# A change to a kernel

A Trainium2 kernel in raw Bass. Each change is traced through the code before it is run; then its result is given, and at the end why.

## The inputs

From the reference program:

~~~python
D_MODEL = 1024
BATCH = 1
SEQ = 256
DEPTH = 1
CHUNK = 64
D_RNN = 1280
H_RNN = 16
RNN_BLOCK = D_RNN // H_RNN
CONV_A = 4
LRU_C = 8.0
H_ATT = 16
HEAD_DIM = 64
D_ATT = H_ATT * HEAD_DIM
Q_BLOCK = 128
D_FF = 3 * D_MODEL
CONV_F = 3
N_BRANCH = 2
D_IN = 2 * D_RNN + 3 * D_ATT + H_ATT + N_BRANCH * D_MODEL
RMS_EPS = 1e-6
DEPTH_2 = 2
N_MIXERS = 2
N_A_LAYERS = (DEPTH_2 + 1) // 2
N_B_LAYERS = DEPTH_2 // 2
HGRN_EXPAND = 128
HGRN_HEADS = D_MODEL // HGRN_EXPAND
HGRN_FDIM = HGRN_HEADS * HGRN_EXPAND
HGRN_IDIM = D_MODEL // HGRN_HEADS
HGRN_CHUNK = 64
ATTN_HEADS = 8
ATTN_HEAD_DIM = D_MODEL // ATTN_HEADS
MOBA_BLOCK = 256
MOBA_TOPK = 3
MOBA_QCHUNK = 32
REL_BUCKETS = 32
REL_MAX_DISTANCE = 1024
D_FF_2 = -(-(8 * D_MODEL) // (3 * 256)) * 256
_drawn_inputs = setup_inputs
def setup_inputs(seed=0):
    out = dict(first_inputs(seed))
    for name, value in second_inputs(seed + 1).items():
        if name != "x":
            out[name + "_2"] = value
    return out
def setup_inputs(seed=0):
    import zlib
    import numpy as np
    out = dict(_drawn_inputs(seed))
    spreads = {}
    factors = {'b_rg_a': 8.0,
     'b_rg_x': 8.0,
     'b_merge': 8.0,
     'conv_f_b': 5.976,
     'norm_mix_2': 6.742,
     'norm_ffn_2': 4.567,
     'hgrn_lb_logits_2': 8.0,
     'hgrn_out_norm_2': 8.0,
     'final_norm_2': 2.832}
    for name, (base, spread) in spreads.items():
        noise = np.random.default_rng([zlib.crc32(name.encode()), seed]).standard_normal(out[name].shape)
        drawn = base * np.exp(spread * noise) if base else spread * noise
        out[name] = __import__('jax').numpy.asarray(drawn.astype(out[name].dtype))
    for name, factor in factors.items():
        out[name] = (out[name] * factor).astype(out[name].dtype)
    return out
~~~

## The kernel

This version passes the check below. Parts that the changes do not touch are left out, as marked.

~~~python
from contextlib import ExitStack
import concourse.bass as bass
from concourse import mybir
F32 = mybir.dt.float32
F32R = mybir.dt.float32r
I32 = mybir.dt.int32
ACT = mybir.ActivationFunctionType
ALU = mybir.AluOpType
AX = mybir.AxisListType
P = 128
S = 256
D = 1024
C = D // P
D_RNN = 1280
R = D_RNN // P
RNN_BLOCK = 80
H_FOX, DH_FOX = 16, 64
H_MOBA, DH_MOBA = 8, 128
BUCKETS = 32
F1 = 3 * D // P
F2 = 2816 // P
EPS = 1e-6
LRU_C = 8.0
NEG = -1.0e30
TINY = 1.0e-18
BLK = 8
# ... lines 27 to 33 stand in the diff
          ("up2", 2 * F2, 2 * F2), ("down2", 24, C)]
PART, TILE = {}, {}
_p = _t = 0
for _name, _parts, _tiles in PHASES:
# ... lines 38 to 45 stand in the diff
                  ("fconv_b", 2 * F1), ("norm_mix", 2 * C), ("norm_ffn", 2 * C), ("lb", 2 * C), ("out_norm", C),
                  ("final", C), ("b_forget", 1)]:
    COLS[_name] = NCOL
    NCOL += _n
EXT = 3 * P
LEVELS, TAKEN = 8, 6
UNITS = 82
def build(nc, stream, par_d, x_d, wf_d, table_d, onehot_d, ident_d, mask_d, lmask_d, out_d):
    scr = nc.dram_tensor("bias_rows", [H_MOBA, P, EXT], F32, kind="Internal")
    row = nc.dram_tensor("bias_row", [H_MOBA, EXT], F32, kind="Internal")
    with ExitStack() as ctx:
        def sb(name, shape, dt=F32):
            return ctx.enter_context(nc.sbuf_tensor(name, shape, dt))
        def sem(name):
            return ctx.enter_context(nc.semaphore(name))
        raw = sb("raw", [P, RING, BLK * P])
        w_hi = sb("w_hi", [P, RING, BLK * P], F32R)
        w_lo = sb("w_lo", [P, RING, BLK * P], F32R)
        h_two = sb("h_two", [P, C, 2, S], F32R)
        u_two = sb("u_two", [P, F1, 2, S], F32R)
        F = sb("work", [P, UNITS, S])
        par = sb("par", [P, NCOL])
        der = sb("derived", [P, 67])
        ident = sb("ident", [P, P])
        mask = sb("mask", [P, EXT])
        ones = sb("ones", [P, P])
        wf = sb("wf", [P, C * H_FOX])
        att_s = sb("att_s", [P, 2, EXT])
        att_pt = sb("att_pt", [P, 2, EXT])
        stat_s = sb("att_stat", [P, 2, 8])
        ncum = sb("ncum", [H_FOX, S])
        cum_t = sb("cum_t", [P, 2, H_FOX])
        bank = [ctx.enter_context(nc.psum_tensor(f"bank{i}", [P, 512], F32)) for i in range(8)]
# ... lines 79 to 81 left out
        u_hi, u_lo = u_two[:, :, 0, :], u_two[:, :, 1, :]
# ... lines 83 to 93 left out
        WF_TWO = u_two[:, 2 * R + 2, :, :].rearrange("p z t -> p (z t)")[:, 0:3 * C * H_FOX].rearrange(
            "p (c z f) -> p c z f", c=C, z=3)
        CUM_ROW = [KZ[0][DH_FOX:DH_FOX + 1, :, :], KZ[1][0:1, :, :]]
        SGA, SGB = F[:, 44:52, :], F[:, 52:60, :]
        RG, IG, ASQ = F[:, 60:70, :], F[:, 70:80, :], att_pt[:, :, 0:S]
        PRA, PRB = F[:, 70:78, :], F[:, 28:36, :]
        LOW = F[:, 27:31, :]
        UB, YB, GB, PB, GR = F[:, 0:4, :], F[:, 4:8, :], F[:, 8:10, :], F[:, 10:12, :], F[:, 0:2, :]
# ... lines 102 to 130 left out
        H_REV, RSTD_REV = u_two[:, 2 * C:3 * C, :, 0:P], F[:, 51, 0:P]
        h_turned, rstd_turned = sem("h_turned"), sem("rstd_turned")
# ... lines 133 to 136 left out
        def col(name, c=0):
            return par[:, COLS[name] + c:COLS[name] + c + 1]
# ... lines 139 to 144 left out
        landed = [sem(f"part_landed{i}") for i in range(RING)]
        hi_ready, lo_ready = sem("hi_ready"), sem("lo_ready")
        part_done, evacuated = sem("part_done"), sem("evacuated")
        x_in = [sem(f"x_half_in{i}") for i in range(2)]
        par_in, gain_in, wf_in, tab_in, cst_in, x_back, lm_in, bias_in = (
            sem(n) for n in ("par_in", "first_gain_in", "wf_in", "table_in", "const_in", "x_back", "lmask_in", "bias_in"))
        row_out, ext_out, out_done = sem("bias_row_out"), sem("bias_rows_out"), sem("out_done")
        ones_ready = sem("ones_ready")
        sq_ready, stat_done, ms_log, rstd_ready = (
            sem(n) for n in ("square_ready", "stat_done", "mean_square_log", "rstd_ready"))
        ht_ready, hh_ready, hl_ready, x_ready = sem("h_ready"), sem("h_hi_ready"), sem("h_lo_ready"), sem("x_ready")
        post_t = sem("post_scaled")
        ext_mm, ext_ready = sem("bias_rows_made"), sem("bias_rows_ready")
        act_step, dve_step, pool_step = sem("act_step"), sem("dve_step"), sem("pool_step")
        der_ready, sp_ln, lb_exp = sem("derived_ready"), sem("softplus_ln"), sem("lb_exp")
        f_mm, f_ln, cum_ready, cumt_mm, cumt_ready, k_zero, cum_rows, qz_one = (
            sem(n) for n in ("f_mm", "f_ln", "cum_ready", "cum_t_mm", "cum_t_ready", "keys_zeroed", "cum_rows_in",
                             "queries_all_one"))
        tap_done, taps_done, xch_ready, xcl_ready = (
            sem(n) for n in ("tap_done", "taps_done", "xc_hi_ready", "xc_lo_ready"))
        gates_evac, ix_done, tanh_done, decay_done, gain_done, root_done, scan_done, ya_done, yah, yal = (
            sem(n) for n in ("gates_evac", "ix_done", "tanh_done", "decay_done", "gain_done", "root_done",
                             "scan_done", "ya_done", "ya_hi_ready", "ya_lo_ready"))
        s_mm, s_evac, mx_done, negmax, exp_done, rsum_done, p_ready, pt_mm, pt_copied, pv_mm, y_hi, y_lo = (
            sem(n) for n in ("scores_mm", "scores_evac", "max_done", "negmax_ready", "exp_done", "rsum_ready",
                             "probs_ready", "probs_t_mm", "probs_t_copied", "pv_mm", "y_hi_ready", "y_lo_ready"))
        merged, mh, ml = sem("merged"), sem("merged_hi"), sem("merged_lo")
        pair_free, gate_ready, uh_ready, ul_ready = (
            sem(n) for n in ("pair_free", "gate_ready", "u_hi_ready", "u_lo_ready"))
        f_ready, k_ready, logf_ready, hcum_ready = sem("f_ready"), sem("k_ready"), sem("logf_ready"), sem("hcum_ready")
        pd_zero, one_row = sem("pd_zeroed"), sem("ones_row_ready")
        arg_ready, dec_ready, x_up, lev_mm, lev_sel, px_copied = (
            sem(n) for n in ("level_args", "level_decay", "level_queries", "level_mm", "level_taken", "cross_copied"))
        logk_ready, ck_ready, pair_keys = sem("log_keys"), sem("keys_in_logs"), sem("neighbour_keys")
        o_mm, o_sq, o_sum, o_gated = sem("o_mm"), sem("o_squared"), sem("o_squares_added"), sem("o_gated")
        bias_masked = sem("bias_masked")
        acc_ready, col_log, col_ready = sem("squares_summed"), sem("column_log"), sem("column_rstd")
        u_conv, f_raw, q_ready, og_ready = sem("conv_tap_ready"), sem("forget_sigmoid"), sem("q_ready"), sem("og_ready")
        oh_hi, oh_lo = sem("o_hi_ready"), sem("o_lo_ready")
        tap_step, col_mm, ga_normed = sem("tap_step"), sem("column_mm"), sem("ga_normed")
        last_sq, pair_sum, xc_tap = sem("last_square"), sem("squares_paired"), sem("xc_tap_ready")
        wf_split, f_normed, sg_ready, ht_pool, fin_scaled = (
            sem(n) for n in ("wf_split", "f_normed", "merge_gate_ready", "result_by_pool", "result_scaled"))
# ... lines 188 to 193 stand in the diff
        class Chain:
            def __init__(self, eng, s):
                self.eng, self.s, self.n = eng, s, 0
            def wait(self, ins):
                ins.then_inc(self.s, 1)
                self.n += 1
                self.eng.wait_ge(self.s, self.n)
        NORMS = {n: i for i, n in enumerate(["mix", "post", "ffn", "post2", "n0", "o", "f0", "n1", "f1", "final"])}
        X_SRC = {"ffn": (x_ready, 0), "n0": (x_ready, C), "f0": (x_ready, 2 * C), "n1": (evacuated, TILE["down1"]),
                 "f1": (evacuated, TILE["mo"]), "final": (evacuated, TILE["down2"])}
# ... lines 204 to 209 left out
        PA_PARTS = [range((R * t - 1) // BLK + 1 if t else 0, (R * t + R - 1) // BLK + 1) for t in range(C)]
# ... lines 211 to 218 left out
        H_COUNT = {n: 8 * i for i, n in enumerate(["mix", "ffn", "n0", "f0", "n1", "f1"])}
        @block.sync
        def _(sp):
            sp.dma_start(par[:, 0:C], par_d[:, 0:C]).then_inc(gain_in, 16)
            for n in range(RING):
                if n < 2:
                    half = slice(n * C // 2, (n + 1) * C // 2)
# ... lines 226 to 229 left out
            loops = (PARTS - RING) // RING
            def load(i, c):
                sp.wait_ge(lo_ready, lin(i, RING, c) - RING + 1)
                src = (stream[bass.ds(lin(i, RING, c), 1), :, :].rearrange("o p f -> p (o f)")
                       if not isinstance(i, int) else stream[c])
                sp.dma_start(raw[:, c % RING, :], src).then_inc(landed[c % RING], 16)
            with sp.Fori(1, 1 + loops) as i:
                for c in range(RING):
                    load(i, c)
            for c in range(RING * (1 + loops), PARTS):
                load(0, c)
        @block.scalar
        def _(act):
            A = nc.scalar.activation
            def hi(i, m, c):
                if isinstance(i, int) and c >= PARTS:
                    return
                slot = c % RING
                act.wait_ge(landed[slot], lin(i, 16 * m // RING, 16 * (c // RING + 1)))
                A(w_hi[:, slot, :], raw[:, slot, :], ACT.Copy).then_inc(hi_ready, 1)
            def multiplied(c, i=0, m=0):
                act.wait_ge(part_done, lin(i, m, c + 1))
# ... lines 252 to 255 left out
            def rms(norm, columns=False):
                act.wait_ge(stat_done, NORMS[norm] + 1)
                eps = der[:, D_EPS:D_EPS + 1]
                A(RSTD, bank[4][:, 0:S], ACT.Ln, scale=1.0 / D, bias=eps).then_inc(ms_log, 1)
                act.wait_ge(ms_log, NORMS[norm] + 1)
                A(RSTD, RSTD, ACT.Exp, scale=-0.5).then_inc(rstd_ready, 1)
                if columns:
                    A(RCOL, bank[4][:, S:S + 2], ACT.Ln, scale=1.0 / D, bias=eps).then_inc(col_log, 1)
# ... lines 264 to 267 left out
            def split(norm, c):
# ... lines 269 to 272 left out
                A(h_hi[:, c, :], X[:, c, :], ACT.Copy, scale=col(NEXT[norm], GAIN0[norm] + c)).then_inc(hh_ready, 1)
# ... lines 274 to 278 left out
            for c in range(C):
                split("mix", c)
                if c % 4 == 3:
                    hi(0, 0, c // 4)
            for c in range(C):
                A(SQ[:, c, :], X[:, c, :], ACT.Square).then_inc(sq_ready, 1)
                if c % 4 == 3:
                    hi(0, 0, 2 + c // 4)
            for t in range(2):
                multiplied(PART["xa"] + t)
                hi(0, 0, PART["xa"] + t + HI_AHEAD)
# ... lines 290 to 295 left out
            for p in range(R // 2):
                pair = (2 * p, 2 * p + 1)
                for t in pair:
                    if t >= 2:
                        multiplied(PART["xa"] + t)
                        hi(0, 0, PART["xa"] + t + HI_AHEAD)
                for t in pair:
                    act.wait_ge(evacuated, TILE["xa"] + t + 1)
                    A(XC[:, t, :], XA[:, t, :], ACT.Identity, scale=col("conv_w", 3 * R + t),
                      bias=col("conv_b", t)).then_inc(xc_tap, 1)
# ... lines 306 to 310 left out
            def exponentials():
                act.wait_ge(f_normed, 1)
                A(e_lam, lam, ACT.Abs).then_inc(act_step, 1)
                A(z, z, ACT.Identity, bias=par[0:H_FOX, COLS["b_forget"]:COLS["b_forget"] + 1]).then_inc(act_step, 1)
# ... lines 315 to 323 left out
            def logarithms():
                act.wait_ge(act_step, 5)
                A(az, az, ACT.Ln, bias=1.0).then_inc(f_ln, 1)
                A(der[:, D_SP:D_SP + R], e_lam, ACT.Ln, bias=1.0).then_inc(sp_ln, 1)
            lam, e_lam = par[:, COLS["lam"]:COLS["lam"] + R], der[:, D_T:D_T + R]
            z, az = att_s[0:H_FOX, 0, 0:S], att_s[0:H_FOX, 1, 0:S]
            def token_pair(name, n, dst, scale):
                multiplied(PART[name] + n + 1)
                for tok in range(2):
                    src = out_of(TILE[name] + n + tok)
                    A(dst[:, 4 * tok + n // 2, :], src, ACT.Copy, scale=scale[:, tok:tok + 1]).then_inc(evacuated, 1)
                for j in range(2):
                    hi(0, 0, PART[name] + n + j + HI_AHEAD)
            act.wait_ge(col_ready, 1)
            for n in range(0, C, 2):
                token_pair("v", n, V, RCOL)
                if n < 4:
                    conv_high(R // 2 - 2 + n // 2)
                if n == 2:
                    exponentials()
                if n == 4:
# ... lines 345 to 358 stand in the diff
                act.wait_ge(gates_evac, R + t + 1)
                A(XC[:, t, :], RG[:, t, :], ACT.Tanh, scale=der[:, D_SP + t:D_SP + t + 1]).then_inc(tanh_done, 1)
                act.wait_ge(tanh_done, t + 1)
                A(RG[:, t, :], RG[:, t, :], ACT.Exp, scale=der[:, D_NSP + t:D_NSP + t + 1]).then_inc(decay_done, 1)
            for t in range(R):
                lru_decay(t)
                multiplied(PART["ga"] + t)
                A(GA[:, t, :], out_of(TILE["ga"] + t), ACT.Copy).then_inc(evacuated, 1)
                hi(0, 0, PART["ga"] + t + HI_AHEAD)
# ... lines 368 to 376 left out
            def exps(n):
                b = n % 2
                act.wait_ge(negmax, n + 1)
                for j, (a, e) in enumerate([(0, P), (P, EXT)]):
                    A(att_s[:, b, a:e], att_s[:, b, a:e], ACT.Exp, bias=stat_s[:, b, 2 + j:3 + j],
# ... lines 382 to 390 left out
            def merge_gate(n):
                act.wait_ge(evacuated, TILE["sa"] + n + 1)
                dst = (SGA if n < C else SGB)[:, n % C, :]
                A(dst, dst, ACT.Sigmoid, bias=col("b_merge", n)).then_inc(sg_ready, 1)
            act.wait_ge(der_ready, 5)
            gates_done = 0
            for s in range(4 * C):
# ... lines 398 to 402 left out
                multiplied(PART["qk"] + s)
                hi(0, 0, PART["qk"] + s + HI_AHEAD)
# ... lines 405 to 413 left out
                for t in SCANS.get(s - 2, []):
                    lru_out(t)
            for t in range(C):
                multiplied(PART["pb"] + t)
                hi(0, 0, PART["pb"] + t + HI_AHEAD)
                for k in SCANS.get(4 * C + t - 2, []):
                    lru_out(k)
            for t in range(C):
                for n in PA_PARTS[t]:
                    multiplied(PART["pa"] + n)
                    hi(0, 0, PART["pa"] + n + HI_AHEAD)
                act.wait_ge(merged, t + 1)
                A(h_hi[:, t, :], PRA[:, t, :], ACT.Copy).then_inc(mh, 1)
            for t in range(C):
                multiplied(PART["wo"] + t)
# ... lines 429 to 432 left out
                A(M[:, t, :], out_of(TILE["wo"] + t), ACT.Copy).then_inc(evacuated, 1)
                if t == C - 1:
                    rms("post")
                hi(0, 0, PART["wo"] + t + HI_AHEAD)
# ... lines 437 to 444 left out
            def up_tiles(i, first=False):
                A(touch, touch, ACT.Gelu_apprx_tanh)
                for p in range(2):
# ... lines 448 to 450 left out
                    act.wait_ge(evacuated, lin(i, 4, TILE["up"] + 2 * p + 2))
                    act.wait_ge(pair_free, lin(i, 2, p + 1))
                    for j in (2 * p, 2 * p + 1):
                        A(YB[:, j, :], UB[:, j, :], ACT.Identity, scale=dcol("fconv_w", i * 4 + (2 * 2 * F1 + j)),
                          bias=dcol("fconv_b", i * 4 + j)).then_inc(u_conv, 1)
# ... lines 456 to 463 left out
            for j in range(F1):
                multiplied(PART["down"] + j)
                if j == F1 - 1:
                    A(SQL, out_of(TILE["down"] + j // 3), ACT.Square).then_inc(last_sq, 1)
                    act.wait_ge(evacuated, TILE["down"] + j // 3)
                    A(M[:, j // 3, :], out_of(TILE["down"] + j // 3), ACT.Copy).then_inc(evacuated, 1)
# ... lines 470 to 487 left out
            for t in range(C):
# ... lines 489 to 491 left out
                act.wait_ge(evacuated, TILE["hf"] + t + 1)
                A(FG_T[:, :, t, :], FG_T[:, :, t, :], ACT.Sigmoid).then_inc(f_raw, 1)
            for t in range(C):
                if t == 2:
                    act.wait_ge(k_ready, C)
                    A(CUM, FG, ACT.Ln).then_inc(logf_ready, 1)
                    A(LK, KK, ACT.Ln, bias=der[:, D_TINY:D_TINY + 1]).then_inc(logk_ready, 1)
                if t == 5:
                    A(later(U_EB[1], 1), later(U_KK, 1), ACT.Copy).then_inc(pair_keys, 1)
                act.wait_ge(evacuated, TILE["hq"] + t + 1)
# ... lines 502 to 513 left out
            def take_wide(l):
                b = 2 ** l
                h = b // 2
                for g in range(2):
                    act.wait_ge(lev_sel, 2 * l + g)
                    act.wait_ge(lev_mm, 2 * l + g + 1)
                    src = bank[4 + 2 * (l % 2) + g][:, :].rearrange("p (z c j) -> p z c j", z=2, c=4)
                    for z in range(2):
                        for n in range(P // b):
                            rows = slice(n * b + z * h, n * b + z * h + h)
# ... lines 524 to 542 left out
            act.wait_ge(evacuated, TILE["hg"] + C - 2)
            A(OG[:, 0:C - 2, :], OG[:, 0:C - 2, :], ACT.Sigmoid).then_inc(og_ready, 1)
# ... lines 545 to 557 left out
            act.wait_ge(evacuated, TILE["hg"] + C)
            A(OG[:, C - 2:C, :], OG[:, C - 2:C, :], ACT.Sigmoid).then_inc(og_ready, 1)
# ... lines 560 to 575 left out
            def swiglu(name):
                with act.Fori(0, 2 * F2 // 4) as i:
                    A(touch, touch, ACT.Silu)
                    for j in range(4):
                        multiplied(PART[name] + j, i, 4)
                        low_half(TILE[name] + j)
                        if j % 2:
                            act.wait_ge(evacuated, lin(i, 4, TILE[name] + j))
# ... lines 584 to 622 left out
            for j in range(3 * C):
# ... lines 624 to 629 left out
                if j % 3 == 2:
                    c = j // 3
                    act.wait_ge(evacuated, TILE["down2"] + c + 1)
                    if c == C - 1:
                        A(SQL, X[:, c, :], ACT.Square).then_inc(last_sq, 1)
                    A(HT[:, c, :], X[:, c, :], ACT.Copy, scale=col("final", c)).then_inc(fin_scaled, 1)
# ... lines 636 to 643 left out
        def _(dve):
            v = nc.vector
            chain = Chain(dve, dve_step)
            def lo(i, m, c):
# ... lines 648 to 651 left out
                v.tensor_tensor(w_lo[:, slot, :], raw[:, slot, :], w_hi[:, slot, :].bitcast(F32),
                                ALU.subtract).then_inc(lo_ready, 1)
            def multiplied(c, i=0, m=0):
                dve.wait_ge(part_done, lin(i, m, c + 1))
# ... lines 656 to 669 left out
            def normed(dst, t):
                v.tensor_tensor(dst, out_of(t), RSTD, ALU.mult).then_inc(evacuated, 1)
            def add_normed(norm, gain, n0, after):
                rstd(norm)
                def scaled(c, n):
                    dve.wait_ge(evacuated, TILE["wo" if norm == "post" else "down"] + c + n)
# ... lines 676 to 702 left out
            step("xa", 0)
            step("xa", 1)
            step("xa", 2)
            rstd("mix")
            dve.wait_ge(par_in, 16)
            def stage_parameters():
                l0, l1 = (par[:, COLS["lb"] + C * r:COLS["lb"] + C * r + C] for r in range(2))
                chain.wait(v.tensor_tensor(der[:, D_LB:D_LB + C], l0, l1, ALU.max))
                for r, l in enumerate((l0, l1)):
# ... lines 712 to 720 left out
            def taps(p):
                pair = (2 * p, 2 * p + 1)
                for j in (1, 2, 3):
                    for t in pair:
# ... lines 725 to 728 left out
                        ins = v.scalar_tensor_tensor(out=XC[:, t, j:S], in0=XA[:, t, 0:S - j],
                                                     scalar=col("conv_w", (3 - j) * R + t), in1=XC[:, t, j:S],
                                                     op0=ALU.mult, op1=ALU.add)
                        ins.then_inc(taps_done if j == 3 else tap_step, 1)
            for p in range(R // 2):
                for t in (2 * p, 2 * p + 1):
                    multiplied(PART["xa"] + t)
                    normed(XA[:, t, :], TILE["xa"] + t)
# ... lines 737 to 769 left out
            for n in range(C):
                if n >= 1:
                    step("v", n)
                if n == 0:
                    dve.wait_ge(f_mm, 1)
                    for k in range(2):
                        rows = slice(32 * k, 32 * k + H_FOX)
                        v.tensor_tensor(att_s[0:H_FOX, k, 0:S], bank[7][rows, 0:S], RSTD[rows, :],
                                        ALU.mult).then_inc(f_part, 1)
                if n == 1:
                    dve.wait_ge(f_part, 2)
                    v.tensor_tensor(att_s[0:H_FOX, 0, 0:S], att_s[0:H_FOX, 0, 0:S], att_s[0:H_FOX, 1, 0:S],
                                    ALU.add).then_inc(f_normed, 1)
# ... lines 783 to 793 stand in the diff
                v.scalar_tensor_tensor(out=XC[:, t, :], in0=ASQ[:, t % 2, :], scalar=1.0, in1=XC[:, t, :],
                                       op0=ALU.add, op1=ALU.mult).then_inc(gain_done, 1)
            def lru_scan(t):
                dve.wait_ge(b_done, t + 1)
                v.tensor_tensor_scan(XC[:, t, :], RG[:, t, :], IG[:, t, :], 0.0, ALU.mult,
                                     ALU.add).then_inc(scan_done, 1)
            def lru_lo(t):
                dve.wait_ge(yah, t + 1)
                v.tensor_tensor(u_lo[:, R + t, :], GA[:, t, :], u_hi[:, R + t, :].bitcast(F32),
                                ALU.subtract).then_inc(yal, 1)
            def maxima(n):
                b = n % 2
                dve.wait_ge(s_evac, 2 * n + 2)
                for j, (a, e) in enumerate([(0, P), (P, EXT)]):
# ... lines 808 to 810 left out
            def probabilities(n):
# ... lines 812 to 815 left out
                for j, (a, e) in enumerate([(0, P), (P, EXT)]):
# ... lines 817 to 822 left out
            def fox_shift(n):
# ... lines 824 to 827 left out
                for j, (a, e) in enumerate([(0, P), (P, EXT)]):
# ... lines 829 to 831 left out
            for t in range(R):
                step("ga", t)
# ... lines 834 to 840 left out
            dve.wait_ge(evacuated, TILE["qk"])
            dve.wait_ge(k_zero, 2)
            dve.wait_ge(qz_one, 2)
            for s in range(4 * C):
                if 0 <= s - 6 < H_FOX and s % 2:
                    head_low((s - 6) // 2, (s - 6) // 2 + 1)
                step("qk", s)
                if 0 <= s - 3 < H_FOX:
                    probabilities(s - 3)
                for t in SCANS.get(s, []):
                    lru_scan(t)
                for t in SCANS.get(s - 3, []):
                    lru_lo(t)
                multiplied(PART["qk"] + s)
                t = s // 2 % C
                if s >= 2 * C:
                    normed((SGA if s < 3 * C else SGB)[:, s % C, :], TILE["qk"] + s)
                elif s % 2:
                    for o in (0, DH_FOX):
                        rows = slice(o, o + DH_FOX)
                        ins = v.tensor_tensor(KZ[o // DH_FOX][rows, t, :], out_of(TILE["qk"] + s)[rows, :], RSTD[rows, :],
                                              ALU.mult)
                    ins.then_inc(evacuated, 1)
                else:
                    for o in (0, DH_FOX):
                        rows = slice(o, o + DH_FOX)
                        ins = v.scalar_tensor_tensor(out=QZ[o // DH_FOX][rows, t, :], in0=out_of(TILE["qk"] + s)[rows, :],
                                                     scalar=DH_FOX ** -0.5, in1=RSTD[rows, :], op0=ALU.mult,
                                                     op1=ALU.mult)
                    ins.then_inc(evacuated, 1)
# ... lines 871 to 876 left out
            for t in range(C):
# ... lines 878 to 883 left out
                v.tensor_tensor(PRB[:, t, :], out_of(TILE["pb"] + t), SGB[:, t, :], ALU.mult).then_inc(evacuated, 1)
# ... lines 885 to 887 left out
            for t in range(C):
# ... lines 889 to 893 left out
                v.tensor_tensor(PRA[:, t, :], out_of(TILE["pa"] + t), SGA[:, t, :], ALU.mult).then_inc(evacuated, 1)
                dve.wait_ge(evacuated, TILE["pa"] + t + 1)
# ... lines 896 to 932 left out
            for j in range(F1):
# ... lines 934 to 940 left out
                if j % 3 == 2 and t < C - 1:
                    dve.wait_ge(low_out, LOW_BEFORE["down"] + t + 1)
                    v.tensor_tensor(M[:, t, :], out_of(TILE["down"] + t), LOW[:, (TILE["down"] + t) % BANKS, :],
                                    ALU.add).then_inc(evacuated, 1)
# ... lines 945 to 952 left out
            def normed_halves(dst, c, t):
                v.tensor_tensor(dst[:, 0, c, :], out_of(t)[:, 0:P], RSTD[:, 0:P], ALU.mult)
                v.tensor_tensor(dst[:, 1, c, ::-1], out_of(t)[:, P:S], RSTD[:, P:S], ALU.mult).then_inc(evacuated, 1)
# ... lines 956 to 1001 left out
            def take(l):
# ... lines 1003 to 1005 left out
                for g in range(2):
# ... lines 1007 to 1010 left out
                    dst = half[:, :, 4 * g * n:4 * (g + 1) * n, :].rearrange("p z (c n) i -> p z c n i", c=4)
                    pick = LM[:, l:l + 1, :, :].rearrange("p l z (n i) -> p z l n i", i=h)
                    src = bank[4 + 2 * (l % 2) + g][:, :].rearrange("p (z c n i) -> p z c n i", z=2, c=4, i=h)
                    v.copy_predicated(dst, pick.to_broadcast([P, 2, 4, n, h]), src).then_inc(lev_sel, 1)
# ... lines 1015 to 1031 left out
            for l in range(3, LEVELS + 1):
# ... lines 1033 to 1038 left out
                if l >= 7:
                    dve.wait_ge(evacuated, TILE["hg"])
# ... lines 1041 to 1065 left out
            for t in range(C):
# ... lines 1067 to 1076 left out
                dve.wait_ge(evacuated, TILE["ho"] + t + 1)
# ... lines 1078 to 1081 left out
            def add_branch(name, per, norm):
                for j in range(per * C):
# ... lines 1084 to 1087 left out
                    if j % per == per - 1:
# ... lines 1089 to 1094 left out
                        v.tensor_tensor(X[:, t, :], X[:, t, :], out_of(TILE[name] + t), ALU.add).then_inc(evacuated, 1)
                if norm != "final":
                    h_low(norm, C - 1)
            def swiglu(name, norm, pairs0):
                step(name, 0)
                rstd(norm)
                def pair_tile(i, j, first=False):
                    if j % 2 == 0:
                        dve.wait_ge(pair_free, lin(i, 2, pairs0 + j // 2 + 1))
                    dst = YB[:, j, :] if j % 2 else GR[:, j // 2, :]
                    dve.wait_ge(low_out, lin(i, 4, LOW_BEFORE[name] + j + 1))
                    v.tensor_tensor(dst, out_of(TILE[name] + j), LOW[:, (TILE[name] + j) % BANKS, :],
# ... lines 1107 to 1110 left out
                    v.tensor_tensor(dst, dst, RSTD, ALU.mult).then_inc(evacuated, 1)
# ... lines 1112 to 1125 left out
            def moba_shift(h):
# ... lines 1127 to 1129 left out
                for j, (a, e) in enumerate([(0, P), (P, EXT)]):
# ... lines 1131 to 1133 left out
            dve.wait_ge(evacuated, TILE["mqk"])
            for s in range(2 * C):
# ... lines 1136 to 1141 left out
                multiplied(PART["mqk"] + s)
# ... lines 1143 to 1161 left out
        def _(pool):
# ... lines 1163 to 1172 left out
            pool.dma_start(onehot, onehot_d).then_inc(tab_in, 16)
            pool.dma_start(table, table_d).then_inc(tab_in, 16)
            pool.dma_start(wf[:, :], wf_d).then_inc(wf_in, 16)
            pool.dma_start(ident[:, :], ident_d).then_inc(cst_in, 16)
            pool.dma_start(mask[:, :], mask_d).then_inc(cst_in, 16)
            g.memset(ONES_ROW, 1.0).then_inc(one_row, 1)
            pair_sums("mix")
            for t in range(R):
# ... lines 1181 to 1186 stand in the diff
            pool.wait_ge(hl_ready, C)
            for k in KZ:
                g.memset(k, 0.0).then_inc(k_zero, 1)
            for q in QZ:
                g.memset(q, 1.0).then_inc(qz_one, 1)
            pool.wait_ge(k_zero, 2)
            pool.wait_ge(cum_ready, 1)
            for o in range(2):
                pool.dma_start(CUM_ROW[o], ncum[o:H_FOX:2, :]).then_inc(cum_rows, 16)
            for t in range(R):
                pool.wait_ge(gates_evac, t + 1)
                pool.wait_ge(xcl_ready, R)
                g.tensor_tensor(IG[:, t, :], IG[:, t, :], XC[:, t, :], ALU.mult).then_inc(ix_done, 1)
            for t in range(R):
# ... lines 1201 to 1203 left out
                g.tensor_tensor(ASQ[:, t % 2, :], RG[:, t, :], RG[:, t, :], ALU.mult).then_inc(square_done, 1)
                pool.wait_ge(evacuated, TILE["ga"] + t + 1)
                g.tensor_tensor(GA[:, t, :], GA[:, t, :], RSTD, ALU.mult).then_inc(ga_normed, 1)
            pool.wait_ge(root_done, 1)
            for t in range(R + 2):
                if t < R:
                    g.tensor_tensor(IG[:, t, :], IG[:, t, :], XC[:, t, :], ALU.mult).then_inc(b_done, 1)
# ... lines 1211 to 1224 left out
            def squares(norm, src, count, n0):
                N = C - 1 if norm in LAST_BY_ACT else C
                for c in range(N):
                    pool.wait_ge(count, n0 + c + 1)
                    if c == 0:
                        chain.wait(g.tensor_tensor(ACC, src[:, c, :], src[:, c, :], ALU.mult))
                    else:
                        chain.wait(g.tensor_tensor(SQT, src[:, c, :], src[:, c, :], ALU.mult))
# ... lines 1233 to 1246 left out
            def swiglu(name, pairs0):
                with pool.Fori(0, F2 // 2) as i:
                    for pair in range(2):
                        products(i, pair, pairs0, evacuated, TILE[name])
            squares("post", M, evacuated, TILE["wo"])
# ... lines 1252 to 1262 left out
            squares("post2", M, evacuated, TILE["down"])
# ... lines 1264 to 1294 left out
        def _(pe):
            mm = nc.tensor.matmul
            def three(t, slot, b, r_two, start, stop, wide=False):
                s = slice(b * P, (b + 1) * P)
                if wide:
                    pair, own = bank[t % BANKS][:, :], bank[t % BANKS][:, 0:S]
                    both = r_two.rearrange("p z t -> p (z t)")
                    if not stop:
                        mm(pair, w_hi[:, slot, s], both, start=start, stop=False)
                    last = mm(own, w_lo[:, slot, s], r_two[:, 0, :], start=False, stop=False)
                    if stop:
                        last = mm(pair, w_hi[:, slot, s], both, start=False, stop=True)
                    return last
                out = bank[t % BANKS][:, 0:S] if isinstance(t, int) else t
                mm(out, w_hi[:, slot, s], r_two[:, 0, :], start=start, stop=False)
                mm(out, w_hi[:, slot, s], r_two[:, 1, :], start=False, stop=False)
                return mm(out, w_lo[:, slot, s], r_two[:, 0, :], start=False, stop=stop)
            def free_bank(i, m, t):
                if t >= BANKS or not isinstance(i, int):
                    pe.wait_ge(evacuated, lin(i, m, t - BANKS + 1))
            def tile(i, c, t, x_two=h_two, low=None, n0=0, blocks=range(BLK), wide=False):
                if blocks[0] == 0:
                    pe.wait_ge(lo_ready, lin(i, 4, c + 1))
# ... lines 1318 to 1322 left out
                if blocks[-1] == BLK - 1:
                    last.then_inc(part_done, 1)
            def tiles(c, t, n, x_two=h_two, wide=False):
# ... lines 1326 to 1355 left out
            def after_norm(norm, name, n, wide=False):
                c, t = PART[name], TILE[name]
                lead = 5 if norm == "f0" else 0
                def block(b, j):
                    pe.wait_ge(hl_ready, H_COUNT[norm] + b + 1)
                    last = three(t + j, (c + j) % RING, b, h_two[:, b, :, :], b == 0, b == BLK - 1, wide)
                    if b == BLK - 1:
                        last.then_inc(part_done, 1)
                pe.wait_ge(lo_ready, c + 1)
# ... lines 1365 to 1367 left out
                pe.wait_ge(lo_ready, c + 2)
                for b in range(lead):
                    block(b, 1)
                for b in range(lead, BLK):
# ... lines 1372 to 1376 left out
                tiles(c + 4, t + 4, n - 4, wide=wide)
            def after_branch(norm, name, n):
# ... lines 1379 to 1382 left out
                pe.wait_ge(lo_ready, c + 3)
                free_bank(0, 0, t + 2)
                for b in range(BLK):
                    pe.wait_ge(hl_ready, H_COUNT[norm] + b + 1)
                    for j in range(3):
                        last = three(t + j, (c + j) % RING, b, h_two[:, b, :, :], b == 0, b == BLK - 1)
                        if b == BLK - 1:
                            last.then_inc(part_done, 1)
# ... lines 1391 to 1394 left out
                tiles(c + 4, t + 4, n - 4)
            def token_tile(c, t, n, tok, low=None, n0=0, rev=False):
                s0 = (c + n) % RING
                if tok == 0:
                    pe.wait_ge(lo_ready, c + n + 2)
                free_bank(0, 0, t + n + tok)
                out = bank[(t + n + tok) % BANKS][:, 0:S].rearrange("p (z f) -> p z f", z=2)
                ts = slice(tok * P, (tok + 1) * P)
                for b in range(BLK):
                    if low is not None:
                        pe.wait_ge(low, n0 + b + 1)
                    f = slice(b * P, (b + 1) * P)
# ... lines 1407 to 1409 left out
                    last = mm(out, x_hi, w_lo[:, s0:s0 + 2, f], start=False, stop=(b == BLK - 1))
                if tok == 1:
                    last.then_inc(part_done, 2)
            def down(name, KT, n0):
                for j in range(24):
                    c, t = PART[name] + j, TILE[name] + j // 3
                    pe.wait_ge(lo_ready, c + 1)
                    if j % 3 == 0:
                        free_bank(0, 0, t)
                    for b in range(min(BLK, KT - BLK * (j % 3))):
                        k = BLK * (j % 3) + b
                        if j < 3:
                            pe.wait_ge(ul_ready, n0 + k + 1)
                        last = three(t, c % RING, b, u_two[:, k, :, :], k == 0, k == KT - 1, j // 3 < C - 1)
                    last.then_inc(part_done, 1)
# ... lines 1425 to 1430 left out
            for t in range(3, R):
# ... lines 1432 to 1436 left out
                tile(0, PART["xa"] + t, TILE["xa"] + t)
# ... lines 1438 to 1440 left out
                if c >= 1:
                    mm(bank[7][0:H_FOX, 0:S], WF_TWO[:, c, 0, :], h_lo[:, c, :], start=False, stop=False)
                last = mm(bank[7][0:3 * H_FOX, 0:S], both, h_hi[:, c, :], start=(c == 0), stop=(c == C - 1))
                if c == 0:
                    mm(bank[7][0:H_FOX, 0:S], WF_TWO[:, c, 0, :], h_lo[:, c, :], start=False, stop=False)
            last.then_inc(f_mm, 1)
            for n in range(0, C, 2):
                for tok in range(2):
# ... lines 1449 to 1473 stand in the diff
            def transposes(n):
                b = n % 2
                pe.wait_ge(p_ready, 2 * n + 2)
                if n >= 1:
                    pe.wait_ge(pt_copied, n)
                for j in range(3):
                    ks = slice(j * P, (j + 1) * P)
                    last = nc.tensor.transpose(bank[6][:, ks], att_s[:, b, ks], ident[:, :])
                last.then_inc(pt_mm, 1)
            def fox_scores(h):
                t, out = h // 2, bank[4 + h % 2]
                pe.wait_ge(evacuated, TILE["qk"] + 2 * t + 2)
# ... lines 1486 to 1511 left out
            pe.wait_ge(gates_evac, 2 * R)
# ... lines 1513 to 1516 left out
            for s in range(3 * C):
                tile(0, PART["qk"] + s, TILE["qk"] + s)
# ... lines 1519 to 1524 left out
            tiles(PART["sb"], TILE["sb"], C)
            pe.wait_ge(y_lo, C)
            tiles(PART["pb"], TILE["pb"], C, u_two)
            for t in range(C):
                for k in range(R):
                    n, b = divmod(R * t + k, BLK)
                    if b == 0:
                        pe.wait_ge(lo_ready, PART["pa"] + n + 1)
# ... lines 1533 to 1536 left out
                    last = three(TILE["pa"] + t, (PART["pa"] + n) % RING, b, u_two[:, R + k, :, :], k == 0, k == R - 1)
                    if b == BLK - 1:
                        last.then_inc(part_done, 1)
# ... lines 1540 to 1579 left out
                token_tile(PART["hi"], TILE["hi"], n, tok, rev=tok == 1)
# ... lines 1581 to 1611 left out
            def out_blocks(b):
                for t in range(3):
                    tile(0, PART["ho"] + t, TILE["ho"] + t, u_two, oh_lo, 0, range(b, b + 1))
# ... lines 1615 to 1623 left out
            for t in range(3, C):
                tile(0, PART["ho"] + t, TILE["ho"] + t, u_two)
# ... lines 1626 to 1632 left out
            def moba_scores(h):
                out = bank[4 + h % 2]
                pe.wait_ge(evacuated, TILE["mqk"] + 2 * h + 2)
# ... lines 1636 to 1652 left out
            def first(t, blocks):
                tile(0, PART["mo"] + t, TILE["mo"] + t, u_two, y_lo, C, blocks)
# ... lines 1655 to 1662 left out
            for t in range(3):
                first(t, range(7 if t < 2 else 4, BLK))
            for t in range(3, C):
                tile(0, PART["mo"] + t, TILE["mo"] + t, u_two)
# ... lines 1667 to 1669 left out
def bucket_of(dist):
    import math
    import numpy as np
    exact = BUCKETS // 2
    n = np.maximum(dist, 0)
    nf = np.maximum(n, exact).astype(np.float32)
    large = exact + (np.log(nf / np.float32(exact)) / np.float32(math.log(1024 / exact))
                     * np.float32(BUCKETS - exact)).astype(np.int32)
    return np.where(n < exact, n, np.minimum(large, BUCKETS - 1))
def kernel(**inputs):
    import numpy as np
    import concourse.bacc as bacc
    from concourse.bass_utils import run_bass_kernel_spmd
    a = {k: np.asarray(x) for k, x in inputs.items()}
    def parts_of(w):
        k, n = w.shape
        per = -(-k // (BLK * P))
        out = np.zeros((n // P, per, P, BLK, P), np.float32)
        for j in range(per):
            rows = w[j * BLK * P:(j + 1) * BLK * P]
            kb = rows.shape[0] // P
            out[:, j, :, :kb, :] = rows.reshape(kb, P, n // P, P).transpose(2, 1, 0, 3)
        return out.reshape(-1, P, BLK * P)
    def packed(w):
# ... lines 1694 to 1711 stand in the diff
    w_in = a["w_in"][0]
    o = np.cumsum([0, D_RNN, D_RNN, D, D, D, H_FOX, D, D])
    xa, ga, q, k, v, f, sa, sb_ = (w_in[:, o[i]:o[i + 1]] for i in range(8))
# ... lines 1715 to 1721 stand in the diff
        parts_of(hf), parts_of(hq), parts_of(hi_), parts_of(hg), parts_of(a["hgrn_w_out_2"][0]),
        parts_of(paired(a["ffn_w13_2"][0])), parts_of(a["ffn_w2_2"][0]),
        parts_of(mv), parts_of(paired(np.concatenate([mq, mk], axis=1))), parts_of(a["moba_w_out_2"][0]),
        parts_of(paired(a["ffn_w13_2"][1])), parts_of(a["ffn_w2_2"][1])])
    assert stream.shape[0] == PARTS
    def cols(x):
        return x.reshape(-1, P).T
    pad = np.zeros(P, np.float32)
    pad[:H_FOX] = a["b_forget"][0]
    par = np.concatenate([
# ... lines 1732 to 1736 left out
    par = np.ascontiguousarray(par)
    assert par.shape == (P, NCOL)
    x_t = np.ascontiguousarray(a["x"][0].T.reshape(C, P, S).transpose(1, 0, 2))
    wf = np.ascontiguousarray(f.reshape(C, P, H_FOX).transpose(1, 0, 2).reshape(P, C * H_FOX))
    onehot = (np.arange(BUCKETS)[:, None] == bucket_of(255 - np.arange(EXT))[None, :]).astype(np.float32)
    ident = np.eye(P, dtype=np.float32)
    causal = np.where(np.arange(P)[None, :] <= np.arange(P)[:, None], 0.0, NEG).astype(np.float32)
    mask = np.concatenate([causal, np.zeros((P, P), np.float32), causal], axis=1)
    s, t = np.arange(P)[:, None], np.arange(P)[None, :]
    later_keys = []
    for l in range(TAKEN):
        b = 2 ** max(l, 1)
        h = b // 2
        for z in range(2):
            q = np.array([n * b + i + (h if (l > 0) != (z == 1) else 0) for n in range(P // b) for i in range(h)])[None, :]
            same = s // b == q // b
            later_keys.append(s == q if l == 0 else same if l == 1 else same & ((s // h) % 2 == z))
    lmask = np.stack(later_keys, axis=1).astype(np.int32)
    arrays = {"stream": stream, "par": par, "x_t": x_t, "wf": wf,
              "table": np.ascontiguousarray(a["rel_bias_table_2"]), "onehot": onehot, "ident": ident,
              "mask": mask, "lmask": np.ascontiguousarray(lmask)}
# ... lines 1758 to 1764 left out
    return np.ascontiguousarray(y.transpose(2, 1, 0).reshape(1, S, D))
~~~

## The check

Each version is built for the chip and then run in the instruction-level simulator with its race detector on. The run must end, and the outputs must be finite and agree with the reference within bounds. A version can fail by a data race, a semaphore race, a deadlock, NaN or inf, wrong values, a read of memory that it has not written, or a refusal by the build. The simulator fills memory that was never written with NaN and refuses most reads of bytes that still belong to an earlier tile. The race detector takes semaphore waits and drains, with what follows from them, as order. Queue order serves between TensorE's matmuls and transposes, except in the row-tile case below; on another engine it does not order a compute instruction's write after an earlier compute instruction's read, whatever the distance. It also counts as data races, when nothing orders them, two engines on one PSUM bank and 32-partition quadrant, reads included; two matmuls from different row tiles of one tiling mode into one bank and quadrant; and two Pool instructions in which different Q7 cores both read or both write the same 16 partitions, the cores being counted from each operand's start partition. A wait on an engine's compute instruction covers its earlier compute instructions. Most reads of SBUF or PSUM bytes last written under another tensor's name are refused, padding included.

## Change 1, to the kernel above

~~~diff
--- before.py
+++ after.py
@@ -27,7 +27,9 @@
 RING = 4
 BANKS = 4
 HI_AHEAD, LO_AHEAD = 4, 3
-PHASES = [("xa", R, R), ("v", C, C), ("gates", 8, 0), ("ga", R, R), ("qk", 2 * C, 2 * C), ("sa", C, C), ("sb", C, C),
+GT = 5
+GATE_ENDS = [7, 15, 21, 29, 35, 4 * 2 * GT]
+PHASES = [("xa", R, R), ("v", C, C), ("gates", len(GATE_ENDS), 0), ("ga", R, R), ("qk", 2 * C, 2 * C), ("sa", C, C), ("sb", C, C),
           ("pb", C, C), ("pa", R, C), ("wo", C, C), ("up", 2 * F1, 2 * F1), ("down", F1, C),
           ("hf", C, C), ("hq", C, C), ("hi", C, C), ("hg", C, C), ("ho", C, C),
           ("up1", 2 * F2, 2 * F2), ("down1", 24, C), ("mv", C, C), ("mqk", 2 * C, 2 * C), ("mo", C, C),
@@ -38,8 +40,8 @@
     PART[_name], TILE[_name] = _p, _t
     _p, _t = _p + _parts, _t + _tiles
 PARTS, TILES = _p, _t
-GATE_IN = [[0, 1], [0, 1, 2], [1, 2, 3], [2, 3, 4], [3, 4]]
-GATE_PARTS = [[0, 1, 2], [3, 4]]
+HALF = P // 2
+GATE_BANKS = [4, 5, 6, 7, 2, 3, 0, 1, 4, 5]
 COLS, NCOL = {}, 0
 for _name, _n in [("mix_pre", C), ("mix_post", C), ("conv_w", 4 * R), ("conv_b", R), ("b_a", R), ("b_x", R),
                   ("lam", R), ("b_merge", 2 * C), ("ffn_pre", C), ("ffn_post", C), ("fconv_w", 3 * 2 * F1),
@@ -188,6 +190,9 @@
         low_out, half_added = sem("low_half_out"), sem("half_added")
         f_part = sem("forget_part_normed")
         square_done, b_done, gelu_done = (sem(n) for n in ("decay_squared", "b_done", "gelu_done"))
+        gates_mm, cross_in = sem("gates_mm"), [sem(f"neighbours_in{g}") for g in range(2)]
+        def gate_out(i):
+            return bank[GATE_BANKS[i // 2]][:, i % 2 * S:i % 2 * S + S]
         block = ctx.enter_context(nc.Block())
         def lin(i, m, c):
             return c if isinstance(i, int) else i * m + c
@@ -345,14 +350,22 @@
                     logarithms()
                     A(touch, touch, ACT.Sigmoid)
             act.wait_ge(row_out, 16)
-            for n in range(8):
-                multiplied(PART["gates"] + n)
-                m, g = n // 4, n // 2 % 2
-                for j, o in enumerate(GATE_PARTS[n % 2]):
-                    src = bank[4 + 2 * (n % 2) + j // 2][:, j % 2 * S:j % 2 * S + S]
-                    dst, b = (IG, "b_x") if m == 0 else (RG, "b_a")
-                    A(dst[:, 5 * g + o, :], src, ACT.Sigmoid, bias=col(b, 5 * g + o)).then_inc(gates_evac, 1)
-                hi(0, 0, PART["gates"] + n + HI_AHEAD)
+            def gate_pair(p):
+                for i in (2 * p, 2 * p + 1):
+                    dst, b = (IG, "b_x") if i < R else (RG, "b_a")
+                    A(dst[:, i % R, :], gate_out(i), ACT.Sigmoid, bias=col(b, i % R)).then_inc(gates_evac, 1)
+            n = 0
+            for p in range(R):
+                while GATE_ENDS[n] < 4 * p + 4:
+                    multiplied(PART["gates"] + n)
+                    hi(0, 0, PART["gates"] + n + HI_AHEAD)
+                    n += 1
+                if p < R - 1:
+                    act.wait_ge(gates_mm, p + 1)
+                else:
+                    multiplied(PART["gates"] + n)
+                gate_pair(p)
+            hi(0, 0, PART["gates"] + n + HI_AHEAD)
             act.wait_ge(der_ready, 4)
             def lru_decay(t):
                 act.wait_ge(ix_done, t + 1)
@@ -783,11 +796,11 @@
                 if n == 2:
                     taps(R // 2 - 1)
                     stage_parameters()
-            for n in range(8):
+            for n in range(len(GATE_ENDS)):
                 step("gates", n)
                 if n == 0:
                     forget_sums()
-                if n == 4:
+                if n == 3:
                     parameters()
             def lru_gain(t):
                 dve.wait_ge(square_done, t + 1)
@@ -1181,6 +1194,12 @@
                 pool.wait_ge(xch_ready, t + 1)
                 g.tensor_tensor(u_lo[:, t, :], XC[:, t, :], u_hi[:, t, :].bitcast(F32),
                                 ALU.subtract).then_inc(xcl_ready, 1)
+                if t % GT == GT - 1:
+                    pool.wait_ge(xcl_ready, t + 1)
+                    f, n = t - GT + 1, R + (GT - 2) * (t // GT)
+                    for rows, f in ((slice(HALF, P), f), (slice(0, HALF), f + 2)):
+                        pool.dma_start(u_two[rows, n:n + GT - 2, :, :],
+                                       u_two[rows, f:f + GT - 2, :, :]).then_inc(cross_in[t // GT], 16)
             pool.wait_ge(ext_ready, 1)
             pool.dma_start(bass.AP(tensor=row, offset=0, ap=[[EXT, H_MOBA], [1, EXT]]), ext).then_inc(row_out, 16)
             pool.wait_ge(hh_ready, C)
@@ -1449,25 +1468,36 @@
                     token_tile(PART["v"], TILE["v"], n, tok)
             pe.wait_ge(xcl_ready, R)
             pe.wait_ge(ext_ready, 1)
-            for n in range(8):
-                c, g = PART["gates"] + n, n // 2 % 2
-                pe.wait_ge(lo_ready, c + 1)
-                if n >= 2:
-                    pe.wait_ge(gates_evac, 5 * (n // 2) - (2 if n % 2 == 0 else 0))
-                b = 0
-                for j, o in enumerate(GATE_PARTS[n % 2]):
-                    out = bank[4 + 2 * (n % 2) + j // 2][:, j % 2 * S:j % 2 * S + S]
-                    for k, f in enumerate(GATE_IN[o]):
-                        last = three(out, c % RING, b, u_two[:, 5 * g + f, :, :], k == 0,
-                                     k == len(GATE_IN[o]) - 1)
-                        b += 1
-                last.then_inc(part_done, 1)
+            def gate_block(b, x, n):
+                if b in [0] + GATE_ENDS[:-1]:
+                    pe.wait_ge(lo_ready, PART["gates"] + n + 1)
+                s = b - ([0] + GATE_ENDS)[n]
+                last = three(gate_out(b // 2), (PART["gates"] + n) % RING, s, u_two[:, x, :, :], b % 2 == 0, b % 2 == 1)
+                if b + 1 == GATE_ENDS[n]:
+                    last.then_inc(part_done, 1)
+                elif b % 4 == 3:
+                    last.then_inc(gates_mm, 1)
+            n = 0
+            for i in range(2 * R):
+                g, o = i % R // GT, i % GT
+                if i == 8:
+                    pe.wait_ge(evacuated, TILE["v"] + C)
+                if i == 16:
+                    pe.wait_ge(gates_evac, 4)
+                if i in (1, GT + 1):
+                    pe.wait_ge(cross_in[g], 32)
+                other = {0: GT * g + 1, GT - 1: R - 2 - GT * (1 - g)}.get(o, R + (GT - 2) * g + o - 1)
+                for j, x in enumerate((GT * g + o, other)):
+                    if 2 * i + j == GATE_ENDS[n]:
+                        n += 1
+                    gate_block(2 * i + j, x, n)
             pe.wait_ge(cst_in, 32)
             pe.wait_ge(cum_ready, 1)
             for b in range(2):
                 last = nc.tensor.transpose(bank[7][:, b * H_FOX:(b + 1) * H_FOX], ncum[:, b * P:(b + 1) * P],
                                            ident[0:H_FOX, 0:H_FOX])
             last.then_inc(cumt_mm, 1)
+            pe.wait_ge(gates_evac, 16)
             tiles(PART["ga"], TILE["ga"], 8)
             for t in range(8, R):
                 tile(0, PART["ga"] + t, TILE["ga"] + t)
@@ -1694,18 +1724,28 @@
         k, n = w.shape
         b = w.reshape(k // P, P, n // P, P).transpose(2, 0, 1, 3).reshape(-1, BLK, P, P)
         return b.transpose(0, 2, 1, 3).reshape(-1, P, BLK * P)
-    def gate_parts(w):
-        out = np.zeros((2, 2, P, BLK, P), np.float32)
-        for g in range(2):
-            dense = np.zeros((5 * P, 5 * P), np.float32)
-            for h in range(8):
-                s = slice(h * RNN_BLOCK, (h + 1) * RNN_BLOCK)
-                dense[s, s] = w[8 * g + h]
-            for n, tiles in enumerate(GATE_PARTS):
-                blocks = [(f, o) for o in tiles for f in GATE_IN[o]]
-                for b, (f, o) in enumerate(blocks):
-                    out[g, n, :, b, :] = dense[f * P:(f + 1) * P, o * P:(o + 1) * P]
-        return out.reshape(4, P, BLK * P)
+    def gate_parts(*ws):
+        out = np.zeros((len(GATE_ENDS), BLK, P, P), np.float32)
+        b = n = 0
+        for w in ws:
+            for g in range(2):
+                dense = np.zeros((GT * P, GT * P), np.float32)
+                for h in range(8):
+                    s = slice(h * RNN_BLOCK, (h + 1) * RNN_BLOCK)
+                    dense[s, s] = w[8 * g + h]
+                for o in range(GT):
+                    cols_o = dense[:, o * P:(o + 1) * P]
+                    if o in (0, GT - 1):
+                        f = 1 if o == 0 else GT - 2
+                        other = cols_o[f * P:(f + 1) * P]
+                    else:
+                        other = np.concatenate([cols_o[(o + 1) * P:(o + 1) * P + HALF], cols_o[o * P - HALF:o * P]])
+                    for x in (cols_o[o * P:(o + 1) * P], other):
+                        if b == GATE_ENDS[n]:
+                            n += 1
+                        out[n, b - ([0] + GATE_ENDS)[n]] = x
+                        b += 1
+        return out.transpose(0, 2, 1, 3).reshape(-1, P, BLK * P)
     def paired(w):
         k, n = w.shape
         return w.reshape(k, 2, n // (2 * P), P).transpose(0, 2, 1, 3).reshape(k, n)
@@ -1715,7 +1755,7 @@
     hq, hf, hi_, hg = (a["hgrn_w_in_2"][0][:, i * D:(i + 1) * D] for i in range(4))
     mq, mk, mv = (a["moba_w_in_2"][0][:, i * D:(i + 1) * D] for i in range(3))
     stream = np.concatenate([
-        parts_of(xa), parts_of(v), gate_parts(a["w_rg_x"][0]), gate_parts(a["w_rg_a"][0]), parts_of(ga),
+        parts_of(xa), parts_of(v), gate_parts(a["w_rg_x"][0], a["w_rg_a"][0]), parts_of(ga),
         parts_of(paired(np.concatenate([q, k], axis=1))), parts_of(sa), parts_of(sb_),
         parts_of(a["w_proj_b"][0]), packed(a["w_proj_a"][0]),
         parts_of(a["w_out"][0]), parts_of(paired(a["w_up"][0])), parts_of(a["w_down"][0]),
~~~

### Trace

1. Hunks in order.
 - PHASES: "gates" goes from 8 parts to 6, and GATE_ENDS = [7,15,21,29,35,40] appears.
 - GATE_BANKS = [4,5,6,7,2,3,0,1,4,5] replaces the part tables.
 - New semaphores gates_mm and cross_in[0..1], and `gate_out(i)`.
 - ACT: gates are evacuated in pairs (bank reads, gates_evac, hi).
 - DVE: six steps, with `parameters()` at n == 3.
 - Pool: four DMAs copy half-tiles of u_two into slots 10..15.
 - PE: a new gate loop of 40 blocks, and `wait_ge(gates_evac, 16)` after the cum transposes.
 - Host: `gate_parts` packs both weights, and the stream list calls it once.

2. Stream and ring. Part sizes are 7, 8, 6, 8, 6 and 5, none above BLK = 8. The host gives 6 parts, which matches PHASES. Later PART values fall by 2. `token_tile` uses `w_lo[:, s0:s0 + 2, f]`; an even shift keeps s0 at 0 or 2, so the slice stays inside four slots. `load` handles any remainder through `range(RING * (1 + loops), PARTS)`. This closes.

3. Is the algebra right? Heads are 80 wide in groups of 640.
 - o=0 needs rows 0..159: tile 0 and tile 1. o=4 needs rows 480..639: tiles 3 and 4.
 - o=1 needs 80..319: tile 0 rows 80..127 and tile 2 rows 0..63 besides its own tile.
 - o=2 needs 240..399, that is 16 rows on each side.
 - o=3 needs 320..559: tile 2 rows 64..127 and tile 4 rows 0..47.
 
 The host's `other` puts the next tile's first 64 rows on partitions 0..63 and the previous tile's last 64 on 64..127. The DMAs at t=4 copy partitions 64..127 of slots 0..2, and partitions 0..63 of slots 2..4, to slots 10..12. At t=9 they copy slots 5..7 and 7..9 to 13..15. The tuple is evaluated before `f` is rebound, so f+2 is correct. PE's `other` is 1 or 6 for o=0, 3 or 8 for o=4, and R+3g+o-1 otherwise. The values agree.

4. Are the copies ordered and legal? Pool waits `xch_ready, t + 1` and then `xcl_ready, t + 1` before issuing, so both halves are complete. Both sides are F32R and the queue is Pool; the Trainium skill says a float32r destination counts as a cast and that casts belong to SWDGE, which this is. Each cross_in[g] gets two increments of 16 and PE waits for 32, so no partial count satisfies it. The wait at i=1 precedes slots 10..12, the one at i=6 precedes 13..15. Later y_a writes to slots 10 and up follow gate evacuation. Any earlier tenants of slots 10..15 would stand in left-out lines and cannot be judged.

5. PE counts. part_done is raised at b = 6, 14, 20, 28, 34, 39. gates_mm is raised at b = 3, 7, ..., 35, nine times; b=39 takes the part_done branch. ACT waits gates_mm up to 9 for p=0..8, and at p=9 waits the last part. Its `while` gives n=1 at p=1, 2 at p=3, 3 at p=5, 4 at p=7, 5 at p=8. Six `hi` calls result. At p=1 ACT waits b=6 and then b=7, which PE issues without needing pair 1. At i=16 PE waits gates_evac 4, which ACT reaches after gates_mm 2. No cycle appears.

6. Bank entry. Pairs 0..2 use banks 4, 5, 6, as the removed code did. Bank 7 is new to the gates, at i=6 and 7. Its earlier content is the f product, which DVE reads in the two `f_part` instructions at v step n=0. The last `taps` on DVE is at n=2, feeding conv_high on ACT, then xch_ready, then xcl_ready R, which PE awaits. That covers the reads. Banks 2, 3, 0, 1 are entered at i=8 after `wait_ge(evacuated, TILE["v"] + C)`. Banks 4 and 5 are re-entered at i=16 after gates_evac 4, which covers pairs 0 and 1.

7. Each pair shares a bank in two halves. The first group is finished before the second's start clears bits, so the sums survive.

8. Bank exit. The ga tiles use banks 0..3 and come after `pe.wait_ge(gates_evac, 16)`, covering pairs 0..7. But the transposes stand before that wait:
 `last = nc.tensor.transpose(bank[7][:, b * H_FOX:(b + 1) * H_FOX], ...)`, after only `wait_ge(cst_in, 32)` and `wait_ge(cum_ready, 1)`. They write bank 7 columns 0..31 on all 128 partitions, while gate_out(6) is bank 7 columns 0..255 and gate_out(7) columns 256..511. ACT reads these in `gate_pair(3)`, raising gates_evac to 7 and 8. Which wait puts those reads before the transposes?

9. PE's gates_evac wait of 4 covers only pairs 0 and 1. The last lo_ready wait in the gate loop is at b=35 with n=5: parts through gates+5. Its hi on ACT is `hi(0, 0, PART["gates"] + 1 + HI_AHEAD)`, issued in the `while` at p=3, just before gate_pair(3). So that chain stops one statement short of the bank 7 reads. Part gates+6, whose hi comes at p=5, is not awaited until the ga tiles.

10. cum_ready is the remaining route. Its increment stands in left-out lines; the name and the Pool and PE uses of `ncum` point to `forget_sums()`, called at DVE step n=0. At n=0, with LO_AHEAD = 3, DVE has reached part gates+3, whose hi ACT issued during v. That route gives nothing after gate_pair(3). An increment inside `parameters()` at n=3, behind lo of gates+6, would cover it.

11. The removed code never put gate outputs in bank 7: index 4 + 2*(n % 2) + j//2 reached 6 at most. So the transposes formerly needed no gate wait, and the new bank use adds one that is not met. PE write against ACT read, same bank, all quadrants, is a conflict of both data and bank. In time ACT may well be finished, but the check asks for order.

12. Weighing. Copies, counts, packing and the other bank reuses close. The one open place is bank 7: the cum transposes are not ordered after ACT's reads of gate tiles 6 and 7, with gates_evac 16 awaited a line too late. The likely forecast is a data race reported there, the reservation being the unseen place of the cum_ready increment.

Verdict before the run: it fails with a data race (chance of passing: 13 in 100).

### Result

The version failed with a data race.

~~~text
PsumBankConflict: PSUM bank conflict (core 0): PE WRITE(bank7) and the earlier Activation READ(bank7) both use PSUM bank 7, partitions 0-31, and nothing orders them: the earlier instruction is Activation instruction #89 and engine PE is only synchronized with Activation instructions through #87.
Prior Instruction I-281 : ACT Activation out=[dt.float32@work_set+19712:[[20992, 128], [1, 256]]] in=[dt.float32@bank7_set+256:[[512, 128], [1, 256]], dt.float32@par_set+83:[[385, 128], [1, 1]], 1, 0] func=ActivationFunctionType.Sigmoid  update:S[gates_evac]++1
Current Instruction I-5142 :  PE Matmult wait:S[cum_ready]>=1 out=[dt.float32@bank7_set:[[512, 128], [1, 16]]] in=[dt.float32@ident_set:[[128, 16], [1, 16]], dt.float32@ncum_set:[[256, 16], [1, 128]]] start_tensor_calc=True stop_tensor_calc=True is_transpose=True tile_size=(32, 128) tile_position=(0, 0) 
~~~

## Trying a fix

Steps 8 and 9 found it. Activation #89 reads `bank7_set+256`, which is `gate_out(7)`; I-5142 is the first cum transpose. PE's coverage ends at #87, short of that read. The printed `gates_evac` wait for 16 must precede both transposes.

~~~diff
--- before.py
+++ after.py
@@ -1494,9 +1494,9 @@
             pe.wait_ge(cst_in, 32)
             pe.wait_ge(cum_ready, 1)
+            pe.wait_ge(gates_evac, 16)
             for b in range(2):
                 last = nc.tensor.transpose(bank[7][:, b * H_FOX:(b + 1) * H_FOX], ncum[:, b * P:(b + 1) * P],
                                            ident[0:H_FOX, 0:H_FOX])
             last.then_inc(cumt_mm, 1)
-            pe.wait_ge(gates_evac, 16)
             tiles(PART["ga"], TILE["ga"], 8)
             for t in range(8, R):
~~~

The count 16 covers pairs 0 to 7, so both reads of bank 7 precede the transposes, and the ga tiles stay covered. ACT reaches pair 7 with `gates_mm` at 8, already raised, and with `hi` of part gates+7, whose load needs `lo` only of gates+3; DVE gives that before a wait on `cumt_mm` is likely. A deadlock is thus unlikely. What remains is a hidden fault at any earlier tenants of slots 10 to 15. Chance of passing: 88 in 100.

The patched version passed the check.

The run confirms that ordering the cum transposes after ACT's bank 7 reads suffices for the check; the patched version was not run on a chip. It cures the fault and keeps the whole change. A count of 8 before the transposes would cover tiles 0 to 7, with the wait for 16 left below them; the patch gives up the overlap of the transposes with ACT's reads of pairs 4 to 7. The forecast's remark on `cumt_mm` rests on left-out lines.

## Why change 1 failed

The PSUM page of the Trainium skill asks that accesses by two engines to one bank and quadrant be ordered, reads included. Before the change, gate outputs stopped at bank 6, so the transposes had no gate read to wait for.

On a chip an overlap raises `PSUM_COLLISION`, and a transpose running first would overwrite columns 0..31 of tile 6. Whether timing allows this was not run.

The trace in hindsight. The trace's forecast was right, and for the real cause: steps 8 and 9 decided it, and both hold. Recounted, part_done is raised at blocks 6, 14, 20, 28, 34 and 39, gates_mm nine times.

Step 10 rested on left-out lines for the cum_ready increment. The message settles that doubt: the transpose carries the cum_ready wait, and PE's order still ends before the read. Steps 4 and 6 also leaned on left-out lines, for any earlier tenants of slots 10 to 15 and for the taps chain; the patched version keeps those lines and was accepted.

To carry over. When a change moves results into PSUM banks that other work already uses, find for each added bank the next write after the new reads and the next access by another engine to the same quadrants. Check that a wait issued before that access covers the last read, directly or through other engines, rather than one issued just after it.
